# A change to a kernel

A Trainium2 kernel in raw Bass. Each change is traced through the code before it is run; then its result is given, and at the end why.

## The inputs

From the reference program:

~~~python
D_MODEL = 1024
BATCH = 1
SEQ = 512
DEPTH = 2
D_FF = 2816
N_MOD = 9
SSD_INNER = 1024
SSD_HEADDIM = 64
SSD_HEADS = SSD_INNER // SSD_HEADDIM
SSD_GROUPS = 2
SSD_STATE = 128
SSD_CONV = 5
SSD_CHUNK = 128
CONV_CH = SSD_INNER + 2 * SSD_GROUPS * SSD_STATE
MLA_HEADS = 8
QK_NOPE = 128
QK_ROPE = 64
V_DIM = 128
Q_LORA = 512
KV_LORA = 256
ATTN_WIDTH = MLA_HEADS * V_DIM
Q_BLOCK = 128
ROPE_THETA = 10000.0
IN_SPLITS = (SSD_INNER, CONV_CH, 2 * SSD_HEADS, Q_LORA, KV_LORA + QK_ROPE)
IN_COLS = sum(IN_SPLITS)
MIX_WIDTH = SSD_INNER + ATTN_WIDTH
EPS = 1e-6
kernel_name = 'hybrid_ssd_mla_macaron_encoder'
~~~

The reference program's inputs, by name, type and shape:

~~~text
x: float32 [1, 512, 1024]
c: float32 [1, 1024]
positions: int32 [1, 512]
ada_w: float32 [2, 1024, 9216]
ada_b: float32 [2, 9216]
norm_g: float32 [2, 3, 1024]
ffn_w_gate: float32 [2, 2, 1024, 2816]
ffn_w_up: float32 [2, 2, 1024, 2816]
ffn_w_down: float32 [2, 2, 2816, 1024]
w_in: float32 [2, 1024, 3424]
conv_w: float32 [2, 5, 1536]
conv_b: float32 [2, 1536]
dt_bias: float32 [2, 2, 16]
a_log: float32 [2, 2, 16]
d_skip: float32 [2, 16]
ssd_norm_g: float32 [2, 1024]
q_norm_g: float32 [2, 512]
w_q_b: float32 [2, 512, 1536]
kv_norm_g: float32 [2, 256]
w_kv_b: float32 [2, 256, 2048]
attn_norm_g: float32 [2, 1024]
w_out: float32 [2, 2048, 1024]
final_norm_g: float32 [1024]
~~~

## The kernel

This version passes the check below. Parts that the changes do not touch are left out, as marked.

~~~python
from contextlib import ExitStack
import numpy as np
import concourse.bass as bass
from concourse import mybir
F32 = mybir.dt.float32
F32R = mybir.dt.float32r
I32 = mybir.dt.int32
ACT = mybir.ActivationFunctionType
ALU = mybir.AluOpType
AXX = mybir.AxisListType.X
P = 128
DEPTH = 2
SEQ = 512
DM = 1024
DFF = 2816
KC = DM // P
FC = DFF // P
TC = SEQ // P
# ... lines 19 to 22 left out
KSZ = 5
CCH = (DM + 2 * GRP * NST) // P
MH = 8
NOPE, ROPE, VD = 128, 64, 128
QL, KVL = 512, 256
QC, KVC = QL // P, KVL // P
EPS = 1e-6
SOFT = 4 * TC
ATT_SCALE = float(NOPE + ROPE) ** -0.5
THETA = 10000.0
ITEM = 8 * P
# ... lines 34 to 36 left out
MX_ITEMS = 1 + CCH + 8 + QC + KVC + 1 + KC + 2 * 5 + KC
FF_ITEMS = UP_ITEMS + DN_ITEMS
NI = 2 * FF_ITEMS + MX_ITEMS
assert NI % 2 == 0 and FF_ITEMS % 2 == 0
TR = [0, 1] + list(range(4, CCH))
I_DT, I_CONV, I_Z = 0, 1, 1 + CCH
I_QA = I_Z + 8
I_KV = I_QA + QC
I_KR = I_KV + KVC
I_OS = I_KR + 1
I_MLA = I_OS + KC
I_OA = I_MLA + 10
P_CW = 0
P_CB = P_CW + CCH * KSZ
P_NG = P_CB + CCH
P_SG = P_NG + 3 * KC
P_QG = P_SG + KC
P_KG = P_QG + QC
P_AG = P_KG + KVC
P_AB = P_AG + KC
P_DB = P_AB + 72
# ... lines 58 to 64 stand in the diff
C1 = 6.28125
C2 = float(np.array([np.array([TWO_PI - C1], np.float32).view(np.int32)[0] & -4096], np.int32).view(np.float32)[0])
C3 = float(TWO_PI - C1 - C2)
ROUND = 1.5 * 2.0 ** 23
PI_IN = 3.1415925
class Signal:
    def __init__(self, sem, per, first=0):
        self.sem, self.per, self.first = sem, per, first
    def at(self, layer, n):
        return layer * self.per + (self.first + n)
# ... lines 75 to 81 left out
def build_trunk(nc, xT, cT, pos, invf, consts, params, finalg, w_up, w_dn, w_mx, w_ada, out):
# ... lines 83 to 85 left out
    def at(name, shape, dt, off):
        return nc.alloc_sbuf_tensor_at(name, shape, dt, offset=off)
# ... lines 88 to 96 left out
    hH = sb("h_hi", [P, KC, SEQ], F32R)
    hL = sb("h_lo", [P, KC, SEQ], F32R)
    raw = [sb(f"w_raw{j}", [P, ITEM]) for j in range(2)]
    wH = [sb(f"w_hi{j}", [P, ITEM], F32R) for j in range(2)]
    wL = [sb(f"w_lo{j}", [P, ITEM], F32R) for j in range(2)]
# ... lines 102 to 105 left out
    par = sb("par", [P, NPAR])
    fing = sb("fing", [P, KC])
    mod = sb("mod", [P, 3, 3, KC])
# ... lines 109 to 114 left out
    stat = sb("norm_stat", [P, 2, 2, TC])
# ... lines 116 to 118 left out
    R0 = top[0]
    K = 1024
# ... lines 121 to 126 left out
    sq = at("scaled", [P, KC, SEQ], F32, R0)
    rawq = at("q_kv_raw", [P, 7, SEQ], F32, R0)
# ... lines 129 to 153 left out
    ofm = at("att_out", [P, MH, SEQ], F32, R0)
    qaH = at("qa_hi", [P, QC, SEQ], F32R, R0 + 16 * K)
    qaL = at("qa_lo", [P, QC, SEQ], F32R, R0 + 24 * K)
    ckH = at("ckv_hi", [P, KVC, SEQ], F32R, R0 + 32 * K)
    ckL = at("ckv_lo", [P, KVC, SEQ], F32R, R0 + 36 * K)
    krH = at("kr_hi", [P, SEQ], F32R, R0 + 40 * K)
    krL = at("kr_lo", [P, SEQ], F32R, R0 + 42 * K)
    kH = at("k_hi", [P, 4, SEQ], F32R, H0)
    kL = at("k_lo", [P, 4, SEQ], F32R, H0 + 8 * K)
    vH = at("v_hi", [P, TC, 4 * VD], F32R, H0 + 16 * K)
    vL = at("v_lo", [P, TC, 4 * VD], F32R, H0 + 24 * K)
    qnH = at("qn_hi", [P, 4, SEQ], F32R, R0 + 60 * K)
# ... lines 166 to 171 stand in the diff
    ptL = at("pT_lo", [P, TC, SEQ], F32R, A0 + 8 * K)
    lsq = at("lora_sq", [P, 6, SEQ], F32, A0)
    pr = at("probs", [P, 4, SEQ], F32, A0 + 16 * K)
# ... lines 175 to 181 left out
    ps = ctx.enter_context(nc.psum_tensor("banks", [P, 8, SEQ], F32))
    cs_dram = nc.dram_tensor("cs_rows_dram", (2, HEADS, SEQ), F32, kind="Internal").ap()
    def sem(name, per=0, first=0):
        return Signal(ctx.enter_context(nc.semaphore(name)), per, first)
# ... lines 186 to 190 left out
    w_used = sem("w_used", NI, 2)
# ... lines 192 to 204 left out
    x_new = sem("x_new", 4 * KC, 2)
# ... lines 206 to 218 left out
    v_step = sem("v_step", DVE_STEPS)
# ... lines 220 to 259 left out
    l_sq = sem("lora_sq_done", 6)
    l_sum = sem("lora_sum", 2)
    l_ms = sem("lora_ms", 2)
    l_rs = sem("lora_rstd", 2)
    l_row = sem("lora_row", 2)
# ... lines 265 to 272 left out
    k_hi = sem("k_hi_done", MH)
    k_lo = sem("k_lo_done", MH)
    v_hi = sem("v_hi_done", 2 * TC)
    v_lo = sem("v_lo_done", 2 * TC)
    qn_hi = sem("qn_hi_done", MH)
    qn_lo = sem("qn_lo_done", MH)
    s_mm = sem("scores_mm", MH * TC)
    s_mx = sem("scores_max", MH * TC)
    s_ex = sem("probs_exp", MH * TC)
    s_nm = sem("probs_done", MH * TC)
    p_tr = sem("probs_T", MH * TC)
    p_hi = sem("pT_hi_done", MH * TC)
    p_lo = sem("pT_lo_done", MH * TC)
    o_mm = sem("o_mm", MH)
    o_ev = sem("o_done", MH)
    a_sq = sem("att_sq_done", MH)
    a_add = sem("att_sq_added", MH - 1)
    a_sum = sem("att_sum", 1)
# ... lines 291 to 297 stand in the diff
    f_ms = sem("f_ms")
    f_rs = sem("f_rs")
    f_row = sem("f_row")
# ... lines 301 to 311 left out
    def _(sp):
# ... lines 313 to 331 left out
        with sp.Fori(0, DEPTH) as l:
            sp.wait_ge(x_new.sem, x_new.at(l, 0))
            sp.wait_ge(go.sem, 1)
            sp.dma_start(par[:, :], rows(params[bass.ds(l, 1), :, :])).then_inc(par_land.sem, 16)
            def item(n, src):
                sp.wait_ge(w_lo.sem, w_lo.at(l, n - 1))
                sp.wait_ge(go.sem, 1)
                slot = n % 2 if isinstance(n, int) else item.slot
                sp.dma_start(raw[slot][:, :], rows(src)).then_inc(w_land[slot].sem, 16)
            def ffn(j, first):
                up = l * (2 * UP_ITEMS) + j * UP_ITEMS
                dn = l * (2 * DN_ITEMS) + j * DN_ITEMS
                def up_items(i):
                    for q in range(4):
                        item.slot = q % 2
                        item(i * 4 + (first + q), w_up[bass.ds(up + i * 4 + q, 1), :, :])
                group = l * 3 + 1 if j == 0 else l * -3 + 3
                with sp.Fori(0, 8) as i:
                    up_items(i)
                    if j:
                        sp.wait_ge(x_new.sem, x_new.at(l, 3 * KC))
# ... lines 353 to 374 left out
    def _(gp):
# ... lines 376 to 380 left out
        for c in range(1, KC):
# ... lines 382 to 384 left out
            gp.tensor_tensor(sqs[:, :], sqs[:, :], ms[:, :], ALU.add).then_inc(sq_add.sem, 1)
        with gp.Fori(0, DEPTH) as l:
            def lo(n, slot):
                gp.wait_ge(w_hi.sem, w_hi.at(l, n + 1))
                gp.tensor_tensor(wL[slot][:, :], raw[slot][:, :], wH[slot][:, :],
                                 ALU.subtract).then_inc(w_lo.sem, 1)
            def zero(n_mod, n_x):
                gp.wait_ge(mod_sum.sem, mod_sum.at(l, n_mod))
                if n_x is not None:
                    gp.wait_ge(x_new.sem, x_new.at(l, n_x))
# ... lines 395 to 422 left out
            def y_lo_part(c):
                for b in range(2):
                    gp.wait_ge(y_hi.sem, y_hi.at(l, 2 * c + b + 1))
                    put = (slice(None), slice(4 * b, 4 * b + 4), slice(c * P, (c + 1) * P))
                    gp.tensor_tensor(hL[put], yt[:, :, :], hH[put],
                                     ALU.subtract).then_inc(y_lo.sem, 1)
# ... lines 429 to 447 left out
            def square_heads(hg):
                for h in range(4 * hg, 4 * hg + 4):
                    gp.wait_ge(o_ev.sem, o_ev.at(l, h + 1))
                    first = asum if h == 0 else asq
# ... lines 452 to 454 left out
                    if h:
                        gp.tensor_tensor(asum[:, :], asum[:, :], asq[:, :],
                                         ALU.add).then_inc(a_add.sem, 1)
                        gp.wait_ge(a_add.sem, a_add.at(l, h))
# ... lines 459 to 469 left out
    def _(act):
# ... lines 471 to 476 left out
        with act.Fori(0, DEPTH) as l:
            def hi(n, slot, nth):
                act.wait_ge(w_land[slot].sem, w_land[slot].at(l, nth * 16))
                act.wait_ge(w_used.sem, w_used.at(l, n - 1))
                act.activation(wH[slot][:, :], raw[slot][:, :], ACT.Copy).then_inc(w_hi.sem, 1)
            def root(dst, src, inverse, n, done):
                act.wait_ge(inverse.sem, inverse.at(l, n))
                act.activation(dst, src, ACT.Sqrt).then_inc(done.sem, 1)
            def norm(n):
                root(stat[:, 0, 1, :], stat[:, 0, 0, :], ms_done, n + 1, rstd_done)
                for c in range(KC):
                    act.wait_ge(u_done.sem, u_done.at(l, n * KC + c + 1))
                    act.activation(hH[:, c, :], sq[:, c, :], ACT.Identity,
                                   bias=mod[:, n, 0, c:c + 1]).then_inc(h_hi.sem, 1)
            def ffn(j, first):
# ... lines 492 to 494 left out
                with act.Fori(0, FC // 2) as i:
                    for s in range(2):
                        n, nth = i * 4 + (first + 2 * s + 2), i * 2 + (first // 2 + s + 2)
                        hi(n, 0, nth)
                        act.wait_ge(w_used.sem, w_used.at(l, i * 4 + (first + 2 * s + 1)))
# ... lines 500 to 503 left out
                        act.activation(ffH[:, bass.ds(i * 2 + s, 1), :].rearrange("p a n -> p (a n)"),
                                       prod[s][:, :], ACT.Copy).then_inc(ff_hi.sem, 1)
# ... lines 506 to 510 left out
            def ahead(n):
                while issued[0] <= n:
                    m = FF_ITEMS + issued[0]
                    hi(m, m % 2, m // 2 + 1)
                    issued[0] += 1
            def used(n):
                ahead(n + 1)
                act.wait_ge(w_used.sem, w_used.at(l, FF_ITEMS + n + 1))
# ... lines 519 to 521 left out
            act.activation(dtf[:, :], ps[0:2 * HEADS, 4, :], ACT.Copy).then_inc(dt_cp.sem, 1)
            for s in range(CCH + 2):
                if s < CCH:
# ... lines 525 to 527 left out
                    act.activation(cbuf[:, s % 2, :], ps[:, s % 2, :], ACT.Identity,
                                   bias=par[:, P_CB + s:P_CB + s + 1],
                                   scale=par[:, P_CW + s * KSZ + 2:P_CW + s * KSZ + 3]
                                   ).then_inc(cen.sem, 1)
                if s == 3:
                    act.wait_ge(d_abs.sem, d_abs.at(l, 1))
                    act.activation(sab, sab, ACT.Exp, scale=-1.0).then_inc(d_exp.sem, 1)
# ... lines 535 to 541 left out
                if s - 2 in TR:
# ... lines 543 to 546 left out
                    act.activation(dst, ps[:, 2 + c % 2, :].rearrange("p (t n) -> p t n", t=TC),
                                   ACT.Copy).then_inc(tev.sem, 1)
            ahead(I_Z + 1)
# ... lines 550 to 572 left out
            for q in range(7):
                if q == 5:
                    ahead(I_QA + q + 1)
                    load_rows(1, 0)
                used(I_QA + q)
                act.activation(rawq[:, q, :], ps[:, 2 + q % 2, :], ACT.Copy).then_inc(q_ev.sem, 1)
            ahead(I_OS + 1)
            for c in range(TC):
# ... lines 581 to 583 left out
                if c == TC - 2:
                    for q in range(6):
                        act.activation(lsq[:, q, :], rawq[:, q, :], ACT.Square
                                       ).then_inc(l_sq.sem, 1)
                act.wait_ge(y_raw.sem, y_raw.at(l, c + 1))
                for g in range(GRP):
                    act.activation(yt2[:, g * SEQ:(g + 1) * SEQ], yb[:, g * SEQ:(g + 1) * SEQ],
                                   ACT.Square, accum_out=ssq[:, g:g + 1]).then_inc(y_sq.sem, 1)
                root(ssq[:, 4:6], ssq[:, 2:4], y_ms, c + 1, y_rs)
                if c + 1 < TC:
# ... lines 594 to 602 stand in the diff
                                   ACT.Copy).then_inc(y_hi.sem, 1)
            def rope_in(r, src):
                if r:
                    act.wait_ge(rp_lo.sem, rp_lo.at(l, r))
                act.activation(rt[0][:, :], src, ACT.Copy).then_inc(rp_in.sem, 1)
            def rope_hi(r, dst):
                act.wait_ge(rp_out.sem, rp_out.at(l, r + 1))
                act.activation(dst, rt[0][:, :], ACT.Copy).then_inc(rp_hi.sem, 1)
            def rope(r, src, dst, item):
# ... lines 612 to 626 stand in the diff
                for h in range(4):
                    act.activation(kH[:, h, :], ps[:, h, :], ACT.Copy).then_inc(k_hi.sem, 1)
                used(i0 + 1)
                for t in range(TC):
                    act.activation(vH[:, t, :], ps[:, 4 + t, :], ACT.Copy).then_inc(v_hi.sem, 1)
                used(i0 + 2)
                rope(1 + 2 * hg, ps[:, 0, :], qrH[:, 0, :], i0 + 4)
                used(i0 + 3)
                for h in range(2):
                    act.activation(qnH[:, h, :], ps[:, 3 + h, :], ACT.Copy).then_inc(qn_hi.sem, 1)
                rope_in(2 + 2 * hg, ps[:, 1, :])
                used(i0 + 4)
                for h in range(2, 4):
                    act.activation(qnH[:, h, :], ps[:, 3 + h, :], ACT.Copy).then_inc(qn_hi.sem, 1)
                rope_hi(2 + 2 * hg, qrH[:, 1, :])
                ahead(i0 + 6)
                for s in range(SOFT + 4):
                    n = SOFT * hg + s
# ... lines 645 to 650 stand in the diff
                        t = m % TC
                        act.wait_ge(p_tr.sem, p_tr.at(l, m + 1))
                        act.activation(ptH[:, :, t * P:(t + 1) * P],
                                       ps[:, 6 + m % 2, :].rearrange("p (k n) -> p k n", k=TC),
                                       ACT.Copy).then_inc(p_hi.sem, 1)
                    if s < SOFT:
                        act.wait_ge(s_mx.sem, s_mx.at(l, n + 1))
                        if n >= 4:
                            act.wait_ge(p_tr.sem, p_tr.at(l, n - 3))
# ... lines 660 to 669 stand in the diff
        act.activation(stat[:, 0, 1, :], stat[:, 0, 0, :], ACT.Sqrt).then_inc(f_rs.sem, 1)
    @block.vector
    def _(dve):
        dve.sem_inc(prod_done.sem, 2)
# ... lines 674 to 682 left out
        def ada_piece(m, scalar, landed, own, piece=ada_in):
            for sig, n in (landed, own):
                dve.wait_ge(sig.sem, n)
            dve.scalar_tensor_tensor(acc[:, m, :], piece[:, m, :], scalar, acc[:, m, :],
                                     ALU.mult, ALU.add).then_inc(ada_done.sem, 1)
        for k in range(KC):
# ... lines 689 to 692 left out
            if k == 1:
# ... lines 694 to 696 left out
                pro(dve.tensor_scalar(kk[:, :], ang[:, :], 1.0 / TWO_PI, ROUND, ALU.mult, ALU.add))
                pro(dve.tensor_scalar(kk[:, :], kk[:, :], -ROUND, None, ALU.add))
                for part in (C1, C2, C3):
                    pro(dve.scalar_tensor_tensor(ang[:, :], kk[:, :], -part, ang[:, :],
                                                 ALU.mult, ALU.add))
                pro(dve.tensor_scalar(tmp[:, :], ang[:, :], np.pi / 2, None, ALU.add))
                pro(dve.tensor_scalar(kk[:, :], tmp[:, :], np.pi, -TWO_PI, ALU.is_gt, ALU.mult))
                pro(dve.tensor_tensor(tmp[:, :], tmp[:, :], kk[:, :], ALU.add))
# ... lines 705 to 708 left out
        dve.sem_inc(x_new.sem, 2)
        with dve.Fori(0, DEPTH) as l:
            do = Chain(dve, v_step, l)
            def modulation(g):
                dve.wait_ge(mod_sum.sem, mod_sum.at(l, g + 1))
                flat = mod[:, g, :, :].rearrange("p a c -> p (a c)")
                do(dve.tensor_tensor(flat, ps[:, 7, 0:ADA_Q],
                                     par[:, P_AB + g * ADA_Q:P_AB + (g + 1) * ADA_Q], ALU.add))
                do(dve.scalar_tensor_tensor(mod[:, g, 1, :], mod[:, g, 1, :], 1.0,
                                            par[:, P_NG + g * KC:P_NG + (g + 1) * KC],
                                            ALU.add, ALU.mult))
                if g != 1:
                    do(dve.tensor_scalar(mod[:, g, 2, :], mod[:, g, 2, :], 0.5, None, ALU.mult))
            def mean(which, bank, n, done):
                dst = stat[:, which, 0, :]
                do(dve.tensor_scalar(dst, ps[:, bank, 0:TC], 1.0 / n, EPS, ALU.mult, ALU.add))
                dve.reciprocal(dst, dst).then_inc(done.sem, 1)
# ... lines 726 to 740 left out
            def residual(d, gate, bank):
                dst = x[:, bass.ds(d, 1), :].rearrange("p a n -> p (a n)")
                dve.scalar_tensor_tensor(dst, ps[:, bank, :], gate, dst,
                                         ALU.mult, ALU.add).then_inc(x_new.sem, 1)
            def square(d, n, new):
                src = x[:, bass.ds(d, 1), :].rearrange("p a n -> p (a n)")
                dve.wait_ge(x_new.sem, x_new.at(l, new))
# ... lines 748 to 750 left out
                dve.tensor_tensor(sqs[:, :], sqs[:, :], ms[:, :], ALU.add).then_inc(sq_add.sem, 1)
            def up_chunks(i, j, first):
                for s in range(2):
                    dve.wait_ge(sg_done.sem, sg_done.at(l, i * 2 + (FC * j + s + 1)))
                    dve.wait_ge(w_used.sem, w_used.at(l, i * 4 + (first + 2 * s + 2)))
# ... lines 756 to 758 left out
                for s in range(2):
                    dve.wait_ge(ff_hi.sem, ff_hi.at(l, i * 2 + (FC * j + s + 1)))
                    ff = bass.ds(i * 2 + s, 1)
                    dve.tensor_tensor(ffL[:, ff, :].rearrange("p a n -> p (a n)"), prod[s][:, :],
                                      ffH[:, ff, :].rearrange("p a n -> p (a n)"),
                                      ALU.subtract).then_inc(ff_lo.sem, 1)
            def ffn(j, first):
# ... lines 766 to 788 left out
                with dve.Fori(0, KC // 2) as i:
                    for q in range(6):
# ... lines 791 to 795 left out
                        if q % 3 == 2:
                            d = i * 2 + q // 3
                            dve.wait_ge(w_used.sem,
# ... lines 799 to 816 left out
            def softplus_end():
# ... lines 818 to 828 left out
                for d in range(2):
                    ea = sea[:, d * HEADS:(d + 1) * HEADS].unsqueeze(1).to_broadcast([P, TC, HEADS])
                    last = dve.scalar_tensor_tensor(adv[:, d, :, :], dtv[:, d, :, :], -1.0, ea,
# ... lines 832 to 877 left out
            def add_state(dst, src, d, c, n):
# ... lines 879 to 883 left out
                dve.tensor_tensor(dst, dst, bank2(0), ALU.add).then_inc(st_up.sem, 1)
# ... lines 885 to 887 left out
            def differences(c, d):
# ... lines 889 to 891 left out
                do(dve.tensor_tensor(dec[:, d, :, :], dec[:, d, :, :], at_s, ALU.subtract))
# ... lines 893 to 911 left out
            def off_parts(c):
# ... lines 913 to 916 left out
                for d, dst in zip(dirs, (yt2, yb)):
                    ins = dve.tensor_tensor(heads(dst[:, :]), heads(bank2(2 + 2 * d)),
                                            per_head(vdec, d, c), ALU.mult)
                    if len(dirs) == 2:
                        do(ins)
                if len(dirs) == 2:
                    ins = dve.tensor_tensor(yt2[:, :], yt2[:, :], yb[:, :], ALU.add)
                ins.then_inc(off_rd.sem, 1)
                dve.wait_ge(off_rd.sem, off_rd.at(l, c + 1))
            def y_features(c, b):
# ... lines 927 to 929 left out
                gain = par[:, P_SG + 4 * b:P_SG + 4 * b + 4].unsqueeze(2).to_broadcast([P, 4, P])
# ... lines 931 to 933 left out
            for c in range(TC):
                off_parts(c)
                dve.wait_ge(yd_mm.sem, yd_mm.at(l, 2 * c + 2))
                dve.tensor_tensor(yb[:, :], bank2(0), yt2[:, :], ALU.add).then_inc(part_rd.sem, 1)
# ... lines 938 to 940 left out
                    masked(c + 1, 0)
                dve.wait_ge(y_sq.sem, y_sq.at(l, 2 * c + 2))
                do(dve.tensor_scalar(ssq[:, 2:4], ssq[:, 0:2], 1.0 / SEQ, EPS, ALU.mult, ALU.add))
# ... lines 944 to 954 stand in the diff
                    dve.tensor_scalar(half, half, ssq[:, 4 + g:5 + g], None,
                                      ALU.mult).then_inc(y_nm.sem, 1)
                if c + 1 < TC:
                    masked(c + 1, 1)
                y_features(c, 0)
# ... lines 960 to 965 stand in the diff
                                         x[:, d, :], ALU.mult, ALU.add).then_inc(x_new.sem, 1)
            def scaled(src, gain, row, n, sig_u, sig_hi, sig_lo, dsts, count):
                def lo(c):
                    dve.wait_ge(sig_hi.sem, sig_hi.at(l, c + 1))
                    h, lo_ = dsts(c)
                    dve.tensor_tensor(lo_, src[:, c, :], h, ALU.subtract).then_inc(sig_lo.sem, 1)
                for c in range(n, n + count):
                    dve.scalar_tensor_tensor(src[:, c, :], src[:, c, :], gain(c), row,
                                             ALU.mult, ALU.mult).then_inc(sig_u.sem, 1)
                    if c > n:
                        lo(c - 1)
                lo(n + count - 1)
            def rope(r, dstH, dstL):
                dve.wait_ge(rp_mm.sem, rp_mm.at(l, r + 1))
                if r:
                    dve.wait_ge(rp_lo.sem, rp_lo.at(l, r))
                do(dve.tensor_tensor(rt[1][:, :], ps[:, 2, :], sinT[:, :], ALU.mult))
                do(dve.tensor_tensor(rt[0][:, :], rt[0][:, :], cosT[:, :], ALU.mult))
                dve.tensor_tensor(rt[0][:, :], rt[0][:, :], rt[1][:, :],
                                  ALU.add).then_inc(rp_out.sem, 1)
                dve.wait_ge(rp_hi.sem, rp_hi.at(l, r + 1))
# ... lines 987 to 1001 stand in the diff
                    dve.wait_ge(k_hi.sem, k_hi.at(l, 4 * hg + h + 1))
                    dve.tensor_tensor(kL[:, h, :], ps[:, h, :], kH[:, h, :],
                                      ALU.subtract).then_inc(k_lo.sem, 1)
                for t in range(TC):
                    dve.wait_ge(v_hi.sem, v_hi.at(l, 4 * hg + t + 1))
                    dve.tensor_tensor(vL[:, t, :], ps[:, 4 + t, :], vH[:, t, :],
                                      ALU.subtract).then_inc(v_lo.sem, 1)
                rope(1 + 2 * hg, qrH[:, 0, :], qrL[:, 0, :])
                for h in range(4):
                    dve.wait_ge(qn_hi.sem, qn_hi.at(l, 4 * hg + h + 1))
# ... lines 1012 to 1018 stand in the diff
                        dve.wait_ge(s_mm.sem, s_mm.at(l, n + 1))
                        if n >= 4:
                            dve.wait_ge(s_nm.sem, s_nm.at(l, n - 3))
# ... lines 1022 to 1027 stand in the diff
                        dve.wait_ge(s_ex.sem, s_ex.at(l, m + 1))
# ... lines 1029 to 1035 stand in the diff
                        dve.wait_ge(p_hi.sem, p_hi.at(l, m + 1))
                        dve.tensor_tensor(ptL[put],
                                          ps[:, 6 + m % 2, :].rearrange("p (k n) -> p k n", k=TC),
                                          ptH[put], ALU.subtract).then_inc(p_lo.sem, 1)
# ... lines 1040 to 1050 stand in the diff
        dve.wait_ge(f_sum.sem, 1)
        dve.tensor_scalar(stat[:, 0, 0, :], ps[:, 6, 0:TC], 1.0 / DM, EPS,
                          ALU.mult, ALU.add).then_inc(p_step.sem, 1)
        dve.wait_ge(p_step.sem, PRO_ANGLES + 1)
        dve.reciprocal(stat[:, 0, 0, :], stat[:, 0, 0, :]).then_inc(f_ms.sem, 1)
# ... lines 1056 to 1060 left out
    def _(pe):
        pe.sem_inc(w_used.sem, 2)
        pe.wait_ge(pos_land.sem, 64)
        def three(dst, aH, aL, bH, bL, first, last):
            pe.matmul(dst, aH, bH, start=first, stop=False)
            pe.matmul(dst, aH, bL, start=False, stop=False)
            return pe.matmul(dst, aL, bH, start=False, stop=last)
        def token_sums(bank, srcs):
            for t in range(TC):
                for k, src in enumerate(srcs):
                    last = pe.matmul(ps[:, bank, t:t + 1], src[:, t * P:(t + 1) * P], ones[:, 0:1],
                                     start=(k == 0), stop=(k == len(srcs) - 1))
            return last
        def token_row(bank, which):
            for t in range(TC):
                last = pe.matmul(ps[:, bank, t * P:(t + 1) * P],
                                 stat[:, which, 1, t:t + 1].to_broadcast([P, P]), ident,
                                 start=True, stop=True)
            return last
        with pe.Fori(0, DEPTH) as l:
# ... lines 1081 to 1087 left out
            def sum_squares(n):
                pe.wait_ge(sq_add.sem, sq_add.at(l, n * KC))
                token_sums(6, [sqs[:, :]]).then_inc(n_sum.sem, 1)
                pe.wait_ge(rstd_done.sem, rstd_done.at(l, n + 1))
                token_row(6, 0).then_inc(n_row.sem, 1)
            def blocks(dst, slot, n, rhsH, rhsL, k0=0, last=KC, width=P, off=0,
                       arrive=None):
                for b in range(n):
                    if arrive is not None:
                        pe.wait_ge(arrive[0].sem, arrive[0].at(l, arrive[1] + b + 1))
                    w = slice(b * width + off, b * width + off + P)
                    k = k0 + b
                    end = three(dst, wH[slot][:, w], wL[slot][:, w], rhsH[:, k, :], rhsL[:, k, :],
                                k == 0, k == last - 1)
                return end
            def ffn(j, first):
# ... lines 1104 to 1107 left out
                with pe.Fori(0, FC // 2) as i:
                    for s in range(2):
                        for q in range(2):
                            free = sg_done if q == 0 else prod_done
                            pe.wait_ge(free.sem, free.at(l, i * 2 + (FC * j + s - 1)))
                            pe.wait_ge(w_lo.sem, w_lo.at(l, i * 4 + (first + 2 * s + q + 1)))
                            blocks(ps[:, 2 * q + s, :], q, KC, hH, hL,
                                   arrive=None if s or q else (h_lo, 2 * j * KC)).then_inc(w_used.sem, 1)
# ... lines 1116 to 1118 left out
                with pe.Fori(0, KC // 2) as i:
                    for q in range(6):
                        s, part = divmod(q, DN_PER)
                        if part == 0:
                            pe.wait_ge(x_new.sem, x_new.at(l, i * 2 + (3 * KC * j + s - 1)))
                        pe.wait_ge(w_lo.sem, w_lo.at(l, i * 6 + (first + UP_ITEMS + q + 1)))
                        n = min(8, FC - 8 * part)
                        pe.wait_ge(ff_lo.sem, ff_lo.at(l, FC * j + 8 * part + n))
                        blocks(ps[:, 4 + s, :], q % 2, n, ffH, ffL, 8 * part,
                               FC).then_inc(w_used.sem, 1)
            ffn(0, 0)
            f = FF_ITEMS
            def ready(n):
                pe.wait_ge(w_lo.sem, w_lo.at(l, f + n + 1))
                return n % 2
            mod_vectors(2)
            sum_squares(1)
            slot = ready(I_DT)
# ... lines 1137 to 1141 left out
            last.then_inc(w_used.sem, 1)
            for s in range(CCH + 2):
                if s < CCH:
                    if s >= 2:
                        pe.wait_ge(conv.sem, conv.at(l, s - 1))
                    slot = ready(I_CONV + s)
                    blocks(ps[:, s % 2, :], slot, KC, hH, hL).then_inc(w_used.sem, 1)
# ... lines 1149 to 1195 left out
            for z in range(2):
                for q in range(4):
                    slot = ready(I_Z + 4 * z + q)
# ... lines 1199 to 1207 left out
                    last.then_inc(w_used.sem, 1)
# ... lines 1209 to 1213 left out
            def off_diagonal(c):
                tok = slice(c * P, (c + 1) * P)
                if c:
                    pe.wait_ge(off_rd.sem, off_rd.at(l, c))
                for d in range(2):
                    if c == (TC - 1 if d else 0):
                        continue
                    src = sbk[:, c, :] if d else sf[c - 1][:, :]
                    for g in range(GRP):
                        last = pe.matmul(ps[:, 2 + 2 * d + g, :], cfm[:, g, tok],
                                         src[:, g * SEQ:(g + 1) * SEQ], start=True, stop=True)
                last.then_inc(off_mm.sem, 1)
                if c:
                    pe.wait_ge(part_rd.sem, part_rd.at(l, c))
                pe.wait_ge(skip_x.sem, skip_x.at(l, c + 1))
                for g in range(GRP):
                    pe.matmul(ps[:, g, :], ident, xw[:, g * SEQ:(g + 1) * SEQ],
                              start=True, stop=False)
            def diagonal(c, d):
                pe.wait_ge(x_dt.sem, x_dt.at(l, 2 * c + d + 1))
                pe.wait_ge(m_ok.sem, m_ok.at(l, 2 * c + d + 1))
                for h in range(HEADS):
                    g, col = divmod(h * HD, SEQ)
                    last = pe.matmul(ps[:, g, col:col + HD], dec[:, d, h, :],
                                     xdt[:, d, h * HD:(h + 1) * HD],
                                     start=False, stop=(h % 8 == 7 and d == 1))
                last.then_inc(yd_mm.sem, 1)
            def transposed(c):
                pe.wait_ge(y_nm.sem, y_nm.at(l, 2 * c + 2))
                if c:
                    pe.wait_ge(y_f.sem, y_f.at(l, 2 * c))
                for b in range(2):
                    for k in range(4):
                        col = (4 * b + k) * P
                        last = pe.transpose(ps[:, 6 + b, k * P:(k + 1) * P], yb[:, col:col + P],
                                            ident)
                    last.then_inc(y_tr.sem, 1)
            pe.wait_ge(cb_ok.sem, cb_ok.at(l, 1))
            for q in range(7):
                if q >= 2:
                    pe.wait_ge(q_ev.sem, q_ev.at(l, q - 1))
                slot = ready(I_QA + q)
                blocks(ps[:, 2 + q % 2, :], slot, KC, hH, hL).then_inc(w_used.sem, 1)
# ... lines 1257 to 1259 left out
                if q == 4:
                    pe.wait_ge(st_up.sem, st_up.at(l, 6))
                    pe.wait_ge(z_ev.sem, z_ev.at(l, 2 * TC))
                    off_diagonal(0)
# ... lines 1264 to 1299 stand in the diff
                    w = slice((k * 4 + h) * P, (k * 4 + h + 1) * P)
                    last = three(ps[:, h, :], wH[slot][:, w], wL[slot][:, w],
                                 ckH[:, k, :], ckL[:, k, :], k == 0, k == KVC - 1)
                return last
            for hg in range(2):
                i0 = I_MLA + 5 * hg
                if hg:
                    pe.wait_ge(o_ev.sem, o_ev.at(l, 4))
                    pe.wait_ge(p_lo.sem, p_lo.at(l, SOFT))
                    last = keys(1, 2)
                else:
                    ready(i0)
                    for h in range(4):
                        last = keys(0, h)
                last.then_inc(w_used.sem, 1)
                slot = ready(i0 + 1)
                if hg == 0:
                    pe.wait_ge(x_new.sem, x_new.at(l, 2 * KC))
                for t in range(TC):
                    tok = slice(t * P, (t + 1) * P)
                    for k in range(KVC):
                        w = slice(k * SEQ, (k + 1) * SEQ)
                        last = three(ps[:, 4 + t, :], ckH[:, k, tok], ckL[:, k, tok],
                                     wH[slot][:, w], wL[slot][:, w], k == 0, k == KVC - 1)
                last.then_inc(w_used.sem, 1)
                pe.wait_ge(k_lo.sem, k_lo.at(l, 4 * hg + 4))
                slot = ready(i0 + 2)
                for p in range(2):
                    last = blocks(ps[:, p, :], slot, QC, qaH, qaL, last=QC, width=2 * P, off=p * P)
                last.then_inc(w_used.sem, 1)
                pe.wait_ge(v_lo.sem, v_lo.at(l, 4 * hg + 4))
                for p in range(2):
                    slot = ready(i0 + 3 + p)
                    for h in range(2):
                        last = blocks(ps[:, 3 + 2 * p + h, :], slot, QC, qaH, qaL, last=QC,
                                      width=2 * P, off=h * P)
                    last.then_inc(w_used.sem, 1)
                    rotate(1 + 2 * hg + p)
                pe.wait_ge(rp_lo.sem, rp_lo.at(l, 2 + 2 * hg))
                pe.wait_ge(qn_lo.sem, qn_lo.at(l, 4 * hg + 4))
                for s in range(SOFT + 4):
                    n = SOFT * hg + s
                    if s == 2:
                        pe.wait_ge(rp_lo.sem, rp_lo.at(l, 3 + 2 * hg))
                    if hg == 0 and s == SOFT:
                        ready(i0 + 5)
                        for h in range(2):
                            keys(1, h)
                    if hg == 0 and s == SOFT + 1:
                        pe.wait_ge(s_ex.sem, s_ex.at(l, SOFT))
                        keys(1, 3)
                    if s < SOFT:
                        h, t = divmod(s, TC)
                        tok = slice(t * P, (t + 1) * P)
                        bank = ps[:, 3 + n % 3, :]
                        if n >= 3:
                            pe.wait_ge(s_ex.sem, s_ex.at(l, n - 2))
                        three(bank, qnH[:, h, tok], qnL[:, h, tok], kH[:, h, :], kL[:, h, :],
                              True, False)
# ... lines 1359 to 1369 stand in the diff
                                         ptH[:, k, :], ptL[:, k, :], k == 0, k == TC - 1)
                        last.then_inc(o_mm.sem, 1)
                    if 3 <= s < SOFT + 3:
                        m = n - 3
                        pe.wait_ge(s_nm.sem, s_nm.at(l, m + 1))
                        if m >= 2:
                            pe.wait_ge(p_lo.sem, p_lo.at(l, m - 1))
                        for k in range(TC):
# ... lines 1378 to 1388 stand in the diff
        pe.wait_ge(f_rs.sem, 1)
        token_row(6, 0).then_inc(f_row.sem, 1)
def chunks(v, n):
# ... lines 1392 to 1399 left out
def up_items(g, u):
    out = []
    for f in range(FC):
        for w in (g, u):
            out.append(blocks_of(w, slice(f * P, (f + 1) * P)))
    return out
def down_items(w):
    out = []
    for d in range(KC):
        b = blocks_of(w, slice(d * P, (d + 1) * P))
        out += [padded(b[:, q * ITEM:(q + 1) * ITEM]) for q in range(DN_PER)]
    return out
def mixer_items(w_in, w_q, w_kv, w_out):
# ... lines 1413 to 1415 left out
    kv0 = qa0 + QL
    items = [padded(blocks_of(w_in, slice(dt0, dt0 + 2 * HEADS)))]
    for c in list(range(KC, CCH)) + list(range(KC)):
        items.append(blocks_of(w_in, slice(xbc0 + c * P, xbc0 + (c + 1) * P)))
    for z in range(2):
        b = blocks_of(w_in, slice(z * SEQ, (z + 1) * SEQ))
        items += [b[:, q * ITEM:(q + 1) * ITEM] for q in range(4)]
    for c in range(QC):
        items.append(blocks_of(w_in, slice(qa0 + c * P, qa0 + (c + 1) * P)))
    for c in range(KVC):
        items.append(blocks_of(w_in, slice(kv0 + c * P, kv0 + (c + 1) * P)))
    kr = np.arange(kv0 + KVL, kv0 + KVL + ROPE)
    items.append(blocks_of(w_in, np.concatenate([kr, kr])))
    for d in range(KC):
        items.append(blocks_of(w_out[:DM], slice(d * P, (d + 1) * P)))
    for hg in range(2):
        hs = range(4 * hg, 4 * hg + 4)
# ... lines 1433 to 1443 left out
def kernel(**inputs):
# ... lines 1445 to 1450 left out
    for m in range(P):
        first = m % ROPE < ROPE // 2
# ... lines 1453 to 1495 left out
~~~

## The check

Each version is built for the chip and then run in the instruction-level simulator with its race detector on. The run must end, and the outputs must be finite and agree with the reference within bounds. A version can fail by a data race, a semaphore race, a deadlock, NaN or inf, wrong values, a read of memory that it has not written, or a refusal by the build. The simulator fills memory that was never written with NaN and refuses most reads of bytes that still belong to an earlier tile. The race detector takes semaphore waits and drains, with what follows from them, as order. Queue order serves between TensorE's matmuls and transposes, except in the row-tile case below; on another engine it does not order a compute instruction's write after an earlier compute instruction's read, whatever the distance. It also counts as data races, when nothing orders them, two engines on one PSUM bank and 32-partition quadrant, reads included; two matmuls from different row tiles of one tiling mode into one bank and quadrant; and two Pool instructions in which different Q7 cores both read or both write the same 16 partitions, the cores being counted from each operand's start partition. A wait on an engine's compute instruction covers its earlier compute instructions. Most reads of SBUF or PSUM bytes last written under another tensor's name are refused, padding included.

## Change 1, to the kernel above

~~~diff
--- before.py
+++ after.py
@@ -58,7 +58,7 @@
 P_AL = P_DB + 2 * HEADS
 P_DS = P_AL + 2 * HEADS
 NPAR = P_DS + HEADS
-DVE_STEPS = 171
+DVE_STEPS = 180
 ADA_Q = 24
 PRO_ANGLES = 12
 TWO_PI = 2 * np.pi
@@ -166,6 +166,11 @@
     qnL = at("qn_lo", [P, 4, SEQ], F32R, R0 + 68 * K)
     qrH = at("qr_hi", [P, 2, SEQ], F32R, R0 + 76 * K)
     qrL = at("qr_lo", [P, 2, SEQ], F32R, R0 + 80 * K)
+    oH = at("o_hi_012", [P, 3, SEQ], F32R, R0 + 48 * K), at("o_hi_3", [P, 1, SEQ], F32R, R0 + 84 * K), \
+        at("o_hi_4567", [P, 4, SEQ], F32R, R0 + 16 * K)
+    oL = at("o_lo_012", [P, 3, SEQ], F32R, R0 + 54 * K), at("o_lo_3", [P, 1, SEQ], F32R, R0 + 86 * K), \
+        at("o_lo_4567", [P, 4, SEQ], F32R, R0 + 24 * K)
+    o_place = [(0, 0), (0, 1), (0, 2), (1, 0), (2, 0), (2, 1), (2, 2), (2, 3)]
     asq = at("att_sq", [P, SEQ], F32, R0 + 44 * K)
     asum = at("att_sq_sum", [P, SEQ], F32, R0 + 46 * K)
     ptH = at("pT_hi", [P, TC, SEQ], F32R, A0)
@@ -291,7 +296,6 @@
     a_ms = sem("att_ms", 1)
     a_rs = sem("att_rstd", 1)
     a_row = sem("att_row", 1)
-    a_u = sem("att_u", MH)
     a_hi = sem("att_hi", MH)
     a_lo = sem("att_lo", MH)
     f_sum = sem("f_sum")
@@ -594,9 +598,6 @@
                     decay_exp(c + 1, 1)
                 if c + 2 < TC:
                     load_rows(c + 2, 0)
-                if c == TC - 1:
-                    for q in range(2):
-                        root(stat[:, q, 1, :], stat[:, q, 0, :], l_ms, q + 1, l_rs)
                 for b in range(2):
                     act.wait_ge(y_f.sem, y_f.at(l, 2 * c + b + 1))
                     act.activation(hH[:, 4 * b:4 * b + 4, c * P:(c + 1) * P], yt[:, :, :],
@@ -612,15 +613,17 @@
                 rope_in(r, src)
                 ahead(item)
                 rope_hi(r, dst)
+            for q in range(2):
+                root(stat[:, 1 - q, 1, :], stat[:, 1 - q, 0, :], l_ms, q + 1, l_rs)
             for c in range(6):
                 if c % 2 == 0:
-                    ahead(I_OS + 2 + c // 2)
+                    ahead(I_OS + 3 + c // 2)
                 act.wait_ge(l_u.sem, l_u.at(l, c + 1))
                 dst = qaH[:, c, :] if c < QC else ckH[:, c - QC, :]
                 act.activation(dst, rawq[:, c, :], ACT.Copy).then_inc(l_hi.sem, 1)
-            ahead(I_OS + 5)
+            ahead(I_OS + 6)
             act.wait_ge(l_lo.sem, l_lo.at(l, 6))
-            rope(0, rawq[:, 6, :], krH[:, :], I_OS + 6)
+            rope(0, rawq[:, 6, :], krH[:, :], I_OS + 7)
             for hg in range(2):
                 i0 = I_MLA + 5 * hg
                 used(i0)
@@ -645,6 +648,9 @@
                     if s > 3 and (s - 3) % TC == 0:
                         h = (n - 3) // TC - 1
                         act.wait_ge(o_mm.sem, o_mm.at(l, h + 1))
+                        tile, i = o_place[h]
+                        act.activation(oH[tile][:, i, :], ps[:, 2, :], ACT.Identity,
+                                       scale=par[:, P_AG + h:P_AG + h + 1]).then_inc(a_hi.sem, 1)
                         act.activation(ofm[:, h, :], ps[:, 2, :], ACT.Copy).then_inc(o_ev.sem, 1)
                     if 3 <= s < SOFT + 3:
                         m = n - 3
@@ -660,10 +666,8 @@
                         act.activation(pr[:, n % 4, :], ps[:, 3 + n % 3, :], ACT.Exp,
                                        bias=sm[:, n % 4, 1:2], scale=ATT_SCALE,
                                        accum_out=sm[:, n % 4, 2:3]).then_inc(s_ex.sem, 1)
+            ahead(I_OA + 2)
             root(stat[:, 0, 1, :], stat[:, 0, 0, :], a_ms, 1, a_rs)
-            for c in range(MH):
-                act.wait_ge(a_u.sem, a_u.at(l, c + 1))
-                act.activation(hH[:, c, :], ofm[:, c, :], ACT.Copy).then_inc(a_hi.sem, 1)
             ahead(MX_ITEMS - 1)
             ffn(1, FF_ITEMS + MX_ITEMS)
         act.wait_ge(f_ms.sem, 1)
@@ -944,11 +948,6 @@
                 dve.reciprocal(ssq[:, 2:4], ssq[:, 2:4]).then_inc(y_ms.sem, 1)
                 if c + 1 < TC:
                     differences(c + 1, 1)
-                if c + 1 == TC:
-                    dve.wait_ge(l_sum.sem, l_sum.at(l, 1))
-                    mean(0, 4, QL, l_ms)
-                    dve.wait_ge(l_sum.sem, l_sum.at(l, 2))
-                    mean(1, 5, KVL, l_ms)
                 dve.wait_ge(y_rs.sem, y_rs.at(l, c + 1))
                 for g in range(GRP):
                     half = yb[:, g * SEQ:(g + 1) * SEQ]
@@ -960,6 +959,10 @@
                 if c + 2 < TC:
                     differences(c + 2, 0)
                 y_features(c, 1)
+            dve.wait_ge(l_sum.sem, l_sum.at(l, 1))
+            mean(1, 5, KVL, l_ms)
+            dve.wait_ge(l_sum.sem, l_sum.at(l, 2))
+            mean(0, 4, QL, l_ms)
             def mix_residual(first, d, bank):
                 dve.wait_ge(w_used.sem, w_used.at(l, f + first + d + 1))
                 dve.scalar_tensor_tensor(x[:, d, :], ps[:, bank + d % 2, :], mod[:, 1, 2, d:d + 1],
@@ -987,15 +990,15 @@
                 dve.tensor_tensor(dstL, rt[0][:, :], dstH, ALU.subtract).then_inc(rp_lo.sem, 1)
             for d in range(KC):
                 mix_residual(I_OS, d, 6)
-                if d < 2:
-                    dve.wait_ge(l_row.sem, l_row.at(l, 1))
-                    scaled(rawq, lambda c: par[:, P_QG + c:P_QG + c + 1], ps[:, 4, :], 2 * d,
+                if d in (1, 2):
+                    dve.wait_ge(l_row.sem, l_row.at(l, 2))
+                    scaled(rawq, lambda c: par[:, P_QG + c:P_QG + c + 1], ps[:, 4, :], 2 * d - 2,
                            l_u, l_hi, l_lo, lambda c: (qaH[:, c, :], qaL[:, c, :]), 2)
-                if d == 2:
+                if d == 3:
                     dve.wait_ge(l_row.sem, l_row.at(l, 2))
                     scaled(rawq, lambda c: par[:, P_KG + c - QC:P_KG + c - QC + 1], ps[:, 5, :], QC,
                            l_u, l_hi, l_lo, lambda c: (ckH[:, c - QC, :], ckL[:, c - QC, :]), KVC)
-                if d == 4:
+                if d == 5:
                     rope(0, krH[:, :], krL[:, :])
             for hg in range(2):
                 for h in range(4):
@@ -1012,7 +1015,7 @@
                     dve.tensor_tensor(qnL[:, h, :], ps[:, 3 + h, :], qnH[:, h, :],
                                       ALU.subtract).then_inc(qn_lo.sem, 1)
                 rope(2 + 2 * hg, qrH[:, 1, :], qrL[:, 1, :])
-                for s in range(SOFT + 3):
+                for s in range(SOFT + 4):
                     n = SOFT * hg + s
                     if s < SOFT:
                         st = sm[:, n % 4, :]
@@ -1022,6 +1025,13 @@
                         do(dve.reduce_max(st[:, 0:1], ps[:, 3 + n % 3, :], AXX))
                         dve.tensor_scalar(st[:, 1:2], st[:, 0:1], -ATT_SCALE, None,
                                           ALU.mult).then_inc(s_mx.sem, 1)
+                    if s > 3 and (s - 3) % TC == 0:
+                        h = (n - 3) // TC - 1
+                        tile, i = o_place[h]
+                        dve.wait_ge(a_hi.sem, a_hi.at(l, h + 1))
+                        dve.scalar_tensor_tensor(oL[tile][:, i, :], ps[:, 2, :],
+                                                 par[:, P_AG + h:P_AG + h + 1], oH[tile][:, i, :],
+                                                 ALU.mult, ALU.subtract).then_inc(a_lo.sem, 1)
                     if 1 <= s < SOFT + 1:
                         m = n - 1
                         st = sm[:, m % 4, :]
@@ -1029,7 +1039,7 @@
                         do(dve.reciprocal(st[:, 3:4], st[:, 2:3]))
                         dve.tensor_scalar(pr[:, m % 4, :], pr[:, m % 4, :], st[:, 3:4], None,
                                           ALU.mult).then_inc(s_nm.sem, 1)
-                    if s >= 3:
+                    if 3 <= s < SOFT + 3:
                         m = n - 3
                         t = m % TC
                         put = (slice(None), slice(None), slice(t * P, (t + 1) * P))
@@ -1040,11 +1050,13 @@
             dve.wait_ge(a_sum.sem, a_sum.at(l, 1))
             mean(0, 6, DM, a_ms)
             dve.wait_ge(a_row.sem, a_row.at(l, 1))
-            scaled(ofm, lambda c: par[:, P_AG + c:P_AG + c + 1], ps[:, 6, :], 0, a_u, a_hi, a_lo,
-                   lambda c: (hH[:, c, :], hL[:, c, :]), MH)
+            do(dve.tensor_copy(pr[:, 2, :], ps[:, 6, :]))
             do(dve.memset(sqs[:, :], 0.0))
             for d in range(KC):
-                mix_residual(I_OA, d, 4)
+                dve.wait_ge(w_used.sem, w_used.at(l, f + I_OA + d + 1))
+                do(dve.tensor_tensor(pr[:, d % 2, :], ps[:, 3 + d % 3, :], pr[:, 2, :], ALU.mult))
+                dve.scalar_tensor_tensor(x[:, d, :], pr[:, d % 2, :], mod[:, 1, 2, d:d + 1], x[:, d, :],
+                                         ALU.mult, ALU.add).then_inc(x_new.sem, 1)
                 square(d, 1, 2 * KC + d + 1)
             ffn(1, FF_ITEMS + MX_ITEMS)
             assert do.n == DVE_STEPS, do.n
@@ -1264,36 +1276,40 @@
                     diagonal(0, 0)
                     diagonal(0, 1)
             pe.wait_ge(q_ev.sem, q_ev.at(l, 7))
-            for c in range(TC):
-                if c + 1 < TC:
-                    off_diagonal(c + 1)
-                    diagonal(c + 1, 0)
-                    transposed(c)
-                    diagonal(c + 1, 1)
-                else:
-                    pe.wait_ge(l_sq.sem, l_sq.at(l, 6))
-                    token_sums(4, [lsq[:, q, :] for q in range(QC)]).then_inc(l_sum.sem, 1)
-                    token_sums(5, [lsq[:, QC + q, :] for q in range(KVC)]).then_inc(l_sum.sem, 1)
-                    transposed(c)
-                    for q in range(2):
-                        pe.wait_ge(l_rs.sem, l_rs.at(l, q + 1))
-                        token_row(4 + q, q).then_inc(l_row.sem, 1)
+            for c in range(TC - 1):
+                off_diagonal(c + 1)
+                diagonal(c + 1, 0)
+                transposed(c)
+                diagonal(c + 1, 1)
+            pe.wait_ge(l_sq.sem, l_sq.at(l, 6))
+            token_sums(5, [lsq[:, QC + q, :] for q in range(KVC)]).then_inc(l_sum.sem, 1)
+            transposed(TC - 1)
+            token_sums(4, [lsq[:, q, :] for q in range(QC)]).then_inc(l_sum.sem, 1)
             def rotate(r):
                 pe.wait_ge(rp_in.sem, rp_in.at(l, r + 1))
                 pe.matmul(ps[:, 2, :], perm, rt[0][:, :], start=True, stop=True
                           ).then_inc(rp_mm.sem, 1)
-            def out_half(first, new, bank, arrive=None):
-                for d in range(KC):
-                    pe.wait_ge(x_new.sem, x_new.at(l, new + d - 1))
-                    slot = ready(first + d)
-                    blocks(ps[:, bank + d % 2, :], slot, KC, hH, hL,
-                           arrive=None if d else arrive).then_inc(w_used.sem, 1)
-                    if first == I_OS and d == 4:
-                        rotate(0)
             pe.wait_ge(y_lo.sem, y_lo.at(l, 2 * TC))
-            out_half(I_OS, KC, 6)
+            for d in range(KC):
+                pe.wait_ge(x_new.sem, x_new.at(l, KC + d - 1))
+                slot = ready(I_OS + d)
+                blocks(ps[:, 6 + d % 2, :], slot, KC, hH, hL).then_inc(w_used.sem, 1)
+                if d == 0:
+                    for q in range(2):
+                        pe.wait_ge(l_rs.sem, l_rs.at(l, q + 1))
+                        token_row(5 - q, 1 - q).then_inc(l_row.sem, 1)
+                if d == 5:
+                    rotate(0)
             pe.wait_ge(l_lo.sem, l_lo.at(l, 6))
             pe.wait_ge(rp_lo.sem, rp_lo.at(l, 1))
+            def out_heads(d, h0, h1):
+                slot = (I_OA + d) % 2
+                for h in range(h0, h1):
+                    tile, i = o_place[h]
+                    w = slice(h * P, (h + 1) * P)
+                    last = three(ps[:, 3 + d % 3, :], wH[slot][:, w], wL[slot][:, w],
+                                 oH[tile][:, i, :], oL[tile][:, i, :], h == 0, h == MH - 1)
+                return last
             def keys(hg, h):
                 slot = (I_MLA + 5 * hg) % 2
                 for k in range(KVC):
@@ -1359,11 +1375,17 @@
                         r = slice((h % 2) * ROPE, (h % 2 + 1) * ROPE)
                         three(bank, qrH[r, h // 2, tok], qrL[r, h // 2, tok], krH[r, :],
                               krL[r, :], False, True).then_inc(s_mm.sem, 1)
+                    if hg and s == SOFT + 3:
+                        pe.wait_ge(a_lo.sem, a_lo.at(l, MH - 1))
+                        pe.wait_ge(s_ex.sem, s_ex.at(l, 2 * SOFT))
+                        ready(I_OA)
+                        out_heads(0, 0, MH - 1)
                     if s > 3 and (s - 3) % TC == 0:
                         h = (n - 3) // TC - 1
                         pe.wait_ge(p_lo.sem, p_lo.at(l, n - 3))
                         if h:
                             pe.wait_ge(o_ev.sem, o_ev.at(l, h))
+                            pe.wait_ge(a_lo.sem, a_lo.at(l, h))
                         col = slice((h % 4) * VD, (h % 4 + 1) * VD)
                         for k in range(TC):
                             last = three(ps[:, 2, :], vH[:, k, col], vL[:, k, col],
@@ -1378,11 +1400,19 @@
                             last = pe.transpose(ps[:, 6 + m % 2, k * P:(k + 1) * P],
                                                 pr[:, m % 4, k * P:(k + 1) * P], ident)
                         last.then_inc(p_tr.sem, 1)
-            pe.wait_ge(a_add.sem, a_add.at(l, MH - 1))
-            token_sums(6, [asum[:, :]]).then_inc(a_sum.sem, 1)
-            pe.wait_ge(a_rs.sem, a_rs.at(l, 1))
-            token_row(6, 0).then_inc(a_row.sem, 1)
-            out_half(I_OA, 2 * KC, 4, (a_lo, 0))
+            for d in range(KC):
+                if d:
+                    ready(I_OA + d)
+                if d >= 3:
+                    pe.wait_ge(x_new.sem, x_new.at(l, 2 * KC + d - 2))
+                pe.wait_ge(a_lo.sem, a_lo.at(l, MH))
+                out_heads(d, 0 if d else MH - 1, MH).then_inc(w_used.sem, 1)
+                if d == 0:
+                    pe.wait_ge(a_add.sem, a_add.at(l, MH - 1))
+                    token_sums(6, [asum[:, :]]).then_inc(a_sum.sem, 1)
+                if d == 1:
+                    pe.wait_ge(a_rs.sem, a_rs.at(l, 1))
+                    token_row(6, 0).then_inc(a_row.sem, 1)
             ffn(1, FF_ITEMS + MX_ITEMS)
         pe.wait_ge(sq_add.sem, sq_add.at(DEPTH, 0))
         token_sums(6, [sqs[:, :]]).then_inc(f_sum.sem, 1)
~~~

### Trace

1. Hunks in order.
- `DVE_STEPS` goes from 171 to 180.
- New tensors `oH` and `oL` sit at R0+48K, 54K, 84K, 86K, 16K and 24K, with `o_place` mapping heads to them.
- `a_u` goes.
- ACT: the two LoRA roots move after the chunk loop with `stat` order 1, 0, and the `ahead` numbers rise by one.
- ACT per head: an Identity from bank 2 to `oH` (`a_hi`) precedes the Copy to `ofm` (`o_ev`); `ahead(I_OA + 2)` replaces the final scaling.
- DVE: the means move, in order bank 5 then bank 4; `scaled` moves to d = 1, 2, 3 and rope 0 to d = 5.
- DVE attention loop: one trip longer, and `oL` is formed from bank 2.
- DVE output: `pr[:, 2, :]` holds the norm row, and the residual goes through `pr` from banks 3 to 5.
- PE: sums and rows move, `out_heads` reads `oH`/`oL`, bank 2 reuse also waits `a_lo`, and the output loop interleaves `a_sum` and `a_row`.

2. Does the step count hold? The means keep their two `do` calls and `scaled` has none. Added are one `do(dve.tensor_copy...)` and eight `do(dve.tensor_tensor(pr...` calls. 171 + 9 = 180, so the assert holds.

3. Do the new tensors overlap live data? One slice is 2 KiB.
- `o_hi_012` covers 48K to 54K and `o_lo_012` covers 54K to 60K, where `qn_hi` starts.
- `qr_lo` ends at 84K; head 3 takes 84K to 88K.
- `o_hi_4567` is exactly `qa_hi`, and `o_lo_4567` is exactly `qa_lo`. Head 4 is first written at hg=1, s=7, after `o_mm.at(l, 5)`. PE issues its last `qaH` matmul of hg=1 before that, and a wait on the later matmul covers it.
- The tensors formerly at 48K to 60K and 84K to 88K are left out, so no fault is claimed there.

4. LoRA norm. PE sends `token_sums(5...)`, `transposed(3)`, then `token_sums(4...)`. Do banks 4 and 5 still have a DVE reader? `off_parts(2)` read them for d=1, and `off_diagonal(3)` waits `off_rd.at(l, 3)` first; `off_parts(3)` uses banks 2 and 3. DVE reaches the `l_sum` waits after `y_nm` and `y_f`, so `transposed(3)` is not blocked. `mean(1, 5...)` gives `l_ms` 1, ACT roots `stat[:, 1]`, and PE runs `token_row(5, 1)`, then `token_row(4, 0)`. The indices agree.

5. Can the weight queue block during I_OS?
- ACT at c=0 does `ahead(I_OS + 3)`, which needs item I_OS+1 used. PE d=1 needs only x_new for d=0, and DVE has no LoRA wait in trip 0.
- DVE at d=1 waits `l_row` 2, posted by PE after block d=0.
- At c=2 and c=4, items +4 and +5 need d=2 and d=3 used; DVE has already formed the needed `l_u` or proceeds to it.
- `rope(0, ..., I_OS + 7)` puts `rp_in` before `ahead`, and item 7 needs d=5 used; `rotate(0)` follows block 5. DVE rope is in trip 5. This drains.

6. Now one head in the attention loop, h=0: s=7, n=7, `h = (7-3)//4-1 = 0`. ACT code:
`act.wait_ge(o_mm.sem, o_mm.at(l, h + 1))`
`act.activation(oH[tile][:, i, :], ps[:, 2, :], ACT.Identity, ...).then_inc(a_hi.sem, 1)`
`act.activation(ofm[:, h, :], ps[:, 2, :], ACT.Copy).then_inc(o_ev.sem, 1)`.
DVE code: `dve.wait_ge(a_hi.sem, a_hi.at(l, h + 1))`, then `dve.scalar_tensor_tensor(oL..., ps[:, 2, :], ...)`.
Is the DVE read of bank 2 ordered against the second ACT read of bank 2? The `a_hi` increment belongs to the Identity, the earlier of the two ACT instructions. It covers what ACT issued before it, not the Copy behind it.

7. Could another wait order that pair? DVE at s=7 has waited `s_mm.at(l, 8)`, `s_nm.at(l, 4)` and its own step. PE posts `s_mm` 8 before it issues the head-0 output matmuls, so it cannot imply the Copy. DVE waits on `s_ex` 7 and `p_hi` 5 only after issuing `oL`; moreover `s_ex` 7 belongs to ACT trip 6. In the other direction, ACT never waits on `a_lo` before the Copy. `o_ev` is awaited by PE and Pool, not by DVE at this point.

8. Is a pair of reads enough? Both cover 128 partitions of bank 2, thus all four quadrants. The Trainium skill's PSUM page says ScalarE and VectorE reading one bank and quadrant at once raises a collision, reads included, even on the same bytes; the check counts it as a data race. The time is unfavourable too: Identity's completion releases DVE just as ACT goes on to Copy. The existing `kH`/`kL` and `ptH`/`ptL` pairs differ, because the next ACT read there goes to another bank. The pair recurs for h=0 to 7.

9. PE's reuse of bank 2: head 1 waits `o_ev.at(l, 1)` and `a_lo.at(l, 1)`, covering both readers. For hg=1, `keys(1, 2)` and rotation follow `p_lo` and `o_ev` 4; `keys(1, 2)` writes bank 2 while head 3's `oL` at s=19 reads it. That DVE instruction follows `p_lo` 16 (m=15, s=18), so `p_lo.at(l, SOFT)` does not cover it, and `o_ev` 4 is ACT's. That is a second unordered pair on bank 2, PE write against DVE read, met later.

10. Output tail. `out_heads(0, 0, 7)` writes bank 3 after `s_ex` 32 and `a_lo` 7. Item I_OA+1 is fetched by `ahead(i0 + 6)`, and `ahead(I_OA + 2)` needs only d=0 used, which PE reaches before `a_rs`. Bank 6 is free, since `a_lo` 8 follows the last `p_lo`. The `pr` slots were released through `p_hi` 32. The per-token row factors out of the matmul, so the algebra holds. x_new at 2·KC+d−2 frees bank 3+d%3 for d≥3. No deadlock appears.

11. Weighing: steps 6 to 8 give a missing order on every schedule, first at head 0 of layer 0; step 9 adds another at the group border. Values and slots otherwise look sound. The forecast is a data race on PSUM bank 2 between ACT's Copy into `ofm` and DVE's `oL` instruction.

Verdict before the run: it fails with a data race (chance of passing: 4 in 100).

### Result

The version failed with a data race.

~~~text
PsumBankConflict: PSUM bank conflict (core 0): DVE READ(banks) and the earlier Activation READ(banks) both use PSUM bank 2, partitions 0-31, and nothing orders them: the earlier instruction is Activation instruction #312 and engine DVE is only synchronized with Activation instructions through #311.
Prior Instruction I-2143 : ACT Activation out=[dt.float32@att_out_101_set:[[4096, 128], [1, 512]]] in=[dt.float32@banks_set+1024:[[4096, 128], [1, 512]], 0, 1, 0] func=ActivationFunctionType.Copy  update:S[o_done]++1
Current Instruction I-4008 : DVE TensorScalarPtr wait:S[att_hi]>=R[DVE_tmp_3540] out=[dt.float32r@o_lo_012_119_set:[[1536, 128], [1, 512]]] in=[dt.float32@banks_set+1024:[[4096, 128], [1, 512]], dt.float32@par_61_set+110:[[270, 128], [1, 1]], dt.float32r@o_hi_012_116_set:[[1536, 128], [1, 512]]] op0=AluOpType.mult reverse0=False op1=AluOpType.subtract reverse1=False apply_transpose=False is_tensor_scalar_addr=False is_scalar_tensor_tensor=True is_tensor_tensor_scan=False negate_second_output=False  update:S[att_lo]++1
~~~

## Trying a fix

Steps 6 to 8 found it: Activation #312 is the `ofm` Copy; DVE's `oL` read waits `att_hi`, reaching only #311, the Identity. Copying first makes `a_hi` cover both reads. Step 9's second gap needs `a_lo` 4 before `keys(1, 2)` overwrites bank 2.

~~~diff
--- before.py
+++ after.py
@@ -650,7 +650,7 @@
                         act.wait_ge(o_mm.sem, o_mm.at(l, h + 1))
                         tile, i = o_place[h]
+                        act.activation(ofm[:, h, :], ps[:, 2, :], ACT.Copy).then_inc(o_ev.sem, 1)
                         act.activation(oH[tile][:, i, :], ps[:, 2, :], ACT.Identity,
                                        scale=par[:, P_AG + h:P_AG + h + 1]).then_inc(a_hi.sem, 1)
-                        act.activation(ofm[:, h, :], ps[:, 2, :], ACT.Copy).then_inc(o_ev.sem, 1)
                     if 3 <= s < SOFT + 3:
                         m = n - 3
@@ -1323,4 +1323,5 @@
                     pe.wait_ge(o_ev.sem, o_ev.at(l, 4))
                     pe.wait_ge(p_lo.sem, p_lo.at(l, SOFT))
+                    pe.wait_ge(a_lo.sem, a_lo.at(l, 4))
                     last = keys(1, 2)
                 else:
~~~

After the swap `a_hi` completes behind both ACT reads, so DVE's bank 2 read follows them. Later heads already wait `a_lo`, and the group border now does too. `a_lo` 4 comes from DVE trip 19 of the first group, which needs only `o_mm` 4, already issued by PE, so no cycle appears. Neither step counts nor space change. The remaining risk is a fault in the left-out lines, chiefly what lives at 48K to 60K and 84K to 88K. Chance of passing: 83 in 100.

The patched version passed the check.

The run confirms both edits together and tests neither alone; the patched version was not run on a chip. The patch cures the fault: both pairs on bank 2 are now ordered. It gives up the overlap of head 3's `oL` read with `keys(1, 2)`, and `oL` now starts behind the Copy as well. The risk named in left-out lines did not show in the run.

## Why change 1 failed

The rule is in the check's text and on the Trainium skill's PSUM page: two engines on one bank and quadrant conflict, reads included, unless a wait orders them, and a wait covers an engine only up to the instruction that posts it. Before the change ACT's Copy was the only read of bank 2 for a head's output; DVE scaled `ofm` later.

A chip would be exposed too: that page measured ScalarE read against VectorE read on one bank and quadrant as `PSUM_COLLISION`, status 1004, mostly with wrong data, when the streams overlap. This kernel was not run on one.

The trace in hindsight. The forecast was right, by the real cause. Steps 6 to 8 decided it.

Step 5 is false in "PE d=1 needs only x_new for d=0". `x_new` starts with 2 and has `first` 2, so `x_new.at(l, KC + d - 1)` at d=1 asks for KC real increments, all from the first FFN; the residual of d=0 is first needed at d=2. Its no-deadlock finding is unaffected.

Step 9's second pair, `keys(1, 2)` against head 3's `oL` read, holds in the printed code, though the first run stopped earlier and no run showed it. The patched version closes it with `a_lo` 4. That instruction also follows DVE's `p_lo` 16, so the `p_lo` wait kept beside it adds no order. Step 3 left the earlier tenants of 48K to 60K and 84K to 88K open on left-out lines; the patched version's run found no fault there.

To carry over. When a change makes one engine read a PSUM bank twice and a second engine read it too, check that every read by the one is ordered against every read by the other on a shared 32-partition quadrant, in either direction, since two reads also collide. Where the second engine reads last, its wait must be posted by the first engine's last read of that bank or by a later compute instruction or drain of that engine, or reach it through a chain of waits.
